# A change to a kernel

A Trainium2 kernel in raw Bass for eight cores. Each change is traced through the code before it is run; then its result is given, and at the end why.

## The reference

~~~python
import math
import jax, jax.numpy as jnp
from jax import lax
import numpy as np
D_MODEL = 2048
BATCH = 8
SEQ = 2048
DEPTH = 1
CHUNK = 64
N_META = 16
E_CONV = D_MODEL // 2
E_SSM = D_MODEL // 2
CONV_WIDTH = 31
SSM_GROUP = 16
SSM_STATE = 64
N_SSM_GROUPS = E_SSM // SSM_GROUP
NORM_EPS = 1e-6
LN_EPS = 1e-5
DT_MIN = 1e-3
DT_MAX = 1e-1
IN_SPLITS = (E_CONV, E_CONV, E_CONV, E_SSM, E_SSM, D_MODEL, D_MODEL)
IN_WIDTH = sum(IN_SPLITS)
kernel_name = "gated_conformer_s5_hybrid_block"
def _rmsnorm(x, gain):
    x32 = x.astype(jnp.float32)
    y = x32 * lax.rsqrt(jnp.mean(x32 * x32, axis=-1, keepdims=True) + NORM_EPS)
    return (y * gain.astype(jnp.float32)).astype(x.dtype)
def _layernorm(x, gain, bias):
    x32 = x.astype(jnp.float32)
    mu = jnp.mean(x32, axis=-1, keepdims=True)
    var = jnp.mean(jnp.square(x32 - mu), axis=-1, keepdims=True)
    y = (x32 - mu) * lax.rsqrt(var + LN_EPS)
    return (y * gain.astype(jnp.float32) + bias.astype(jnp.float32)).astype(x.dtype)
def _split_columns(p):
    idx = np.cumsum(IN_SPLITS)[:-1].tolist()
    return jnp.split(p, idx, axis=-1)
def _conformer_conv(v, g, z, dw_w, dw_b, ln_g, ln_b):
    a = v * jax.nn.sigmoid(g)
    a = lax.conv_general_dilated(
        a, dw_w.astype(a.dtype), window_strides=(1,),
        padding=[(CONV_WIDTH - 1, 0)],
        dimension_numbers=("NWC", "WIO", "NWC"),
        feature_group_count=E_CONV) + dw_b
    a = _layernorm(a, ln_g, ln_b)
    a = jax.nn.silu(a)
    return a * jax.nn.silu(z)
def _s5_scan(u, lam_re, lam_im, log_step, b_re, b_im, c_re, c_im, d_skip):
    bsz, L, _ = u.shape
    u32 = u.astype(jnp.float32).reshape(bsz, L, N_SSM_GROUPS, SSM_GROUP)
    lam = lax.complex(jnp.minimum(lam_re.astype(jnp.float32), -1e-4),
                      lam_im.astype(jnp.float32))
    step = jnp.exp(log_step.astype(jnp.float32))[:, None]
    lam_bar = jnp.exp(lam * step)
    b_mat = lax.complex(b_re.astype(jnp.float32), b_im.astype(jnp.float32))
    b_bar = ((lam_bar - 1.0) / lam)[..., None] * b_mat
    bu = jnp.einsum("gph,blgh->blgp", b_bar, u32.astype(jnp.complex64))
    a = jnp.broadcast_to(lam_bar, bu.shape)
    def combine(left, right):
        a_l, b_l = left
        a_r, b_r = right
        return a_r * a_l, a_r * b_l + b_r
    _, states = lax.associative_scan(combine, (a, bu), axis=1)
    c_mat = lax.complex(c_re.astype(jnp.float32), c_im.astype(jnp.float32))
    y = jnp.real(jnp.einsum("ghp,blgp->blgh", c_mat, states))
    y = y + d_skip.astype(jnp.float32).reshape(N_SSM_GROUPS, SSM_GROUP) * u32
    return y.reshape(bsz, L, E_SSM).astype(u.dtype)
def setup_inputs(seed: int = 0) -> dict:
    key = jax.random.key(seed)
    ks = jax.random.split(key, 24)
    f32 = jnp.float32
    nrm = lambda k, shape, scale: jax.random.normal(k, shape, f32) * scale
    n_idx = jnp.arange(SSM_STATE, dtype=f32)
    lam_re = -0.5 + 0.01 * jax.random.normal(ks[10], (N_SSM_GROUPS, SSM_STATE), f32)
    lam_im = math.pi * n_idx[None, :] + 0.01 * jax.random.normal(ks[11], (N_SSM_GROUPS, SSM_STATE), f32)
    log_step = jax.random.uniform(ks[12], (N_SSM_GROUPS,), f32,
                                  math.log(DT_MIN), math.log(DT_MAX))
    return {
        "x": nrm(ks[0], (BATCH, SEQ, D_MODEL), 1.0),
        "meta": nrm(ks[1], (N_META, D_MODEL), 1.0),
        "norm_g": 1.0 + nrm(ks[2], (D_MODEL,), 0.01),
        "w_in": nrm(ks[3], (D_MODEL, IN_WIDTH), D_MODEL ** -0.5),
        "b_gate": nrm(ks[4], (2 * D_MODEL,), 0.01),
        "dw_w": nrm(ks[5], (CONV_WIDTH, 1, E_CONV), CONV_WIDTH ** -0.5),
        "dw_b": nrm(ks[6], (E_CONV,), 0.01),
        "ln_g": 1.0 + nrm(ks[7], (E_CONV,), 0.01),
        "ln_b": nrm(ks[8], (E_CONV,), 0.01),
        "w_conv": nrm(ks[9], (E_CONV, D_MODEL), E_CONV ** -0.5),
        "lam_re": lam_re,
        "lam_im": lam_im,
        "log_step": log_step,
        "b_re": nrm(ks[13], (N_SSM_GROUPS, SSM_STATE, SSM_GROUP), (2 * SSM_GROUP) ** -0.5),
        "b_im": nrm(ks[14], (N_SSM_GROUPS, SSM_STATE, SSM_GROUP), (2 * SSM_GROUP) ** -0.5),
        "c_re": nrm(ks[15], (N_SSM_GROUPS, SSM_GROUP, SSM_STATE), (2 * SSM_STATE) ** -0.5),
        "c_im": nrm(ks[16], (N_SSM_GROUPS, SSM_GROUP, SSM_STATE), (2 * SSM_STATE) ** -0.5),
        "d_skip": nrm(ks[17], (E_SSM,), 1.0),
        "w_glu": nrm(ks[18], (E_SSM, E_SSM), E_SSM ** -0.5),
        "b_glu": nrm(ks[19], (E_SSM,), 0.01),
        "w_ssm": nrm(ks[20], (E_SSM, D_MODEL), E_SSM ** -0.5),
        "w_out": nrm(ks[21], (D_MODEL, D_MODEL), D_MODEL ** -0.5),
        "final_g": 1.0 + nrm(ks[22], (D_MODEL,), 0.01),
    }
def reference(x, meta, norm_g, w_in, b_gate, dw_w, dw_b, ln_g, ln_b, w_conv,
              lam_re, lam_im, log_step, b_re, b_im, c_re, c_im, d_skip,
              w_glu, b_glu, w_ssm, w_out, final_g):
    bsz = x.shape[0]
    h = jnp.concatenate(
        [jnp.broadcast_to(meta[None].astype(x.dtype), (bsz, N_META, D_MODEL)), x], axis=1)
    for _ in range(DEPTH):
        xn = _rmsnorm(h, norm_g)
        proj = jnp.einsum("bld,de->ble", xn, w_in)
        v_c, g_c, z_c, u_s, z_s, gl_c, gl_s = _split_columns(proj)
        y_c = _conformer_conv(v_c, g_c, z_c, dw_w, dw_b, ln_g, ln_b)
        y_s = _s5_scan(u_s, lam_re, lam_im, log_step, b_re, b_im, c_re, c_im, d_skip)
        y_s = jax.nn.gelu(y_s)
        y_s = y_s * jax.nn.sigmoid(jnp.einsum("ble,ef->blf", y_s, w_glu) + b_glu)
        y_s = y_s * jax.nn.silu(z_s)
        gate_c = jax.nn.sigmoid(gl_c + b_gate[:D_MODEL])
        gate_s = jax.nn.sigmoid(gl_s + b_gate[D_MODEL:])
        merged = (gate_c * jnp.einsum("ble,ed->bld", y_c, w_conv)
                  + gate_s * jnp.einsum("ble,ed->bld", y_s, w_ssm))
        h = h + jnp.einsum("bld,de->ble", merged, w_out)
    out = _rmsnorm(h, final_g)
    return out[:, N_META:, :]
~~~

## The kernel

This version passes the check below. Parts that the changes do not touch are left out, as marked.

~~~python
import heapq
import math
from contextlib import ExitStack
import numpy as np
import concourse.bass as bass
import concourse.mybir as mybir
from concourse.bass_utils import run_bass_kernel_spmd
F32 = mybir.dt.float32
BF16 = mybir.dt.bfloat16
AF = mybir.ActivationFunctionType
ALU = mybir.AluOpType
D = 2048
SEQ = 2048
NM = 16
L = SEQ + NM
# ... lines 16 to 21 left out
NORM_EPS = 1e-6
# ... lines 23 to 35 left out
class Buf:
    __slots__ = ("ivs", "ov", "lw", "rd", "psum", "before")
    registry = {}
    def __init__(self, *ivs, psum=False):
        self.ivs, self.psum, self.lw, self.rd, self.before = ivs, psum, [], [], None
        self.ov = [self]
        seen = {id(self)}
        for (r, lo, hi) in ivs:
            lst = Buf.registry.setdefault(r, [])
            for (l2, h2, o) in lst:
                if l2 < hi and lo < h2 and id(o) not in seen:
                    seen.add(id(o))
                    self.ov.append(o)
                    o.ov.append(self)
            lst.append((lo, hi, self))
# ... lines 51 to 53 left out
class Sched:
# ... lines 55 to 57 left out
        self.src = {}
        self.order = {e: [] for e in self.ENG}
    def op(self, eng, fns, dur, reads=(), writes=(), prio=50, dsrc=None, nbytes=0, margin=0.0, after=(),
           tab=None, parts=()):
        o = Op()
        o.eng, o.dur, o.prio, o.dsrc, o.nbytes, o.margin = eng, dur, prio, dsrc, nbytes, margin
        o.fns = fns if isinstance(fns, list) else [fns]
        o.seq, o.tab = len(self.ops), tab
        deps = {}
        for b in reads:
            for v in b.ov:
                for p in v.lw:
                    deps[p.seq] = p
                if v.psum:
                    for p in v.rd:
                        if p.eng != eng:
                            deps[p.seq] = p
        for b in writes:
            for v in b.ov:
                for p in v.lw:
                    deps[p.seq] = p
                for p in v.rd:
                    deps[p.seq] = p
        for b in parts:
            if b.before is None or b.rd:
                b.before = {p.seq: p for v in b.ov for p in v.lw + v.rd}
                b.lw, b.rd = [], []
            else:
                for v in b.ov:
                    if v is not b:
                        b.before.update((p.seq, p) for p in v.lw + v.rd)
            deps.update(b.before)
        for p in after:
            deps[p.seq] = p
        for b in reads:
            b.rd.append(o)
        for b in writes:
            b.lw, b.rd, b.before = [o], [], None
        for b in parts:
            b.lw.append(o)
        o.deps = [p for p in deps.values() if p is not o]
        self.ops.append(o)
        return o
# ... lines 101 to 254 left out
    def resolve(self, sems):
        self.esrc = {e: Src(sems(e)) for e in self.ENG if e != "sp"}
# ... lines 257 to 259 left out
        for _, o in self.log:
# ... lines 261 to 276 left out
            for s, (v, p) in sorted(need.items(), key=lambda kv: -kv[1][1].seq):
                if kn.get(s, 0) >= v:
                    continue
                waits.append((s.sem, v))
# ... lines 281 to 297 left out
            self.prog[e].append((waits, o, sig))
    def emit(self, name, eng):
        for waits, o, sig in self.prog[name]:
            for sem, v in waits:
                eng.wait_ge(sem, v)
# ... lines 303 to 307 left out
def build():
    nc = bass.Bass("TRN2", target_bir_lowering=False)
    Buf.registry = {}
    S = Sched()
# ... lines 312 to 315 left out
    final_g = din("final_g", [D])
# ... lines 317 to 322 left out
    w_out = din("w_out", [2, 128, 16384])
# ... lines 324 to 333 left out
    m_scr = scratch("m_scr", [16, 128, 1024])
    es = ExitStack()
    with es:
        def sb(name, cols, dt):
            return es.enter_context(nc.sbuf_tensor(name, [128, cols], dt))
        XM = sb("XM", 16 * L, BF16)
        CY = sb("CY", 32768, BF16)
        WS = sb("WS", 16384, BF16)
        ST = sb("ST", 22320, BF16)
# ... lines 343 to 346 left out
        ps2 = [es.enter_context(nc.psum_tensor(f"ps{i}", [128, 1024], F32)) for i in range(4)]
        ps = [ps2[j // 2][:, (j % 2) * 512:(j % 2 + 1) * 512] for j in range(8)]
        psB = [Buf(psum=True) for _ in range(8)]
        def sems(name):
            return es.enter_context(nc.semaphore("s_" + name))
        def view(region, lo, nbytes, dt=BF16):
            ap = REG[region][:, lo // 2:(lo + nbytes) // 2] if region != "SM" else REG[region][:, lo // 4:(lo + nbytes) // 4]
            if region != "SM" and dt is F32:
                ap = ap.bitcast(F32)
            return ap
        def tile(region, lo, nbytes, dt=BF16):
            return view(region, lo, nbytes, dt), Buf((region, lo, lo + nbytes))
        def act(out_, in_, func, bias=0.0, scale=1.0, accum=None, n=512, reads=(), writes=(), **kw):
            kw["tab"] = {AF.Sqrt: "sqrt", AF.Exp: "exp", AF.Ln: "exp", AF.Sin: "silu", AF.Tanh: "silu", AF.Silu: "silu",
                         AF.Sigmoid: "sigmoid", AF.Gelu_apprx_tanh: "gelu"}.get(func)
            if accum is None:
                f = lambda e: e.activation(out=out_, in_=in_, func=func, bias=bias, scale=scale)
            else:
                f = lambda e: e.activation(out=out_, in_=in_, func=func, bias=bias, scale=scale, accum_out=accum)
            return S.op("act", f, 0.22 + n / 1200.0, reads, writes, **kw)
        def tt(out_, in0, in1, op, n=512, rate=0.96, reads=(), writes=(), eng="dve", **kw):
            d = 0.15 + n / (rate * 1000.0) if eng == "dve" else 0.3 + n * 2.2e-3
            return S.op(eng, lambda e: e.tensor_tensor(out=out_, in0=in0, in1=in1, op=op), d, reads, writes, **kw)
        def ts(out_, in0, s1, s2, op0, op1=None, n=512, rate=0.96, reads=(), writes=(), eng="dve", **kw):
            d = 0.15 + n / (rate * 1000.0)
            if op1 is None:
                f = lambda e: e.tensor_scalar(out=out_, in0=in0, scalar1=s1, scalar2=None, op0=op0)
            else:
                f = lambda e: e.tensor_scalar(out=out_, in0=in0, scalar1=s1, scalar2=s2, op0=op0, op1=op1)
            return S.op(eng, f, d, reads, writes, **kw)
        def stt(out_, in0, scalar, in1, op0, op1, n=512, reads=(), writes=(), **kw):
            return S.op("dve", lambda e: e.scalar_tensor_tensor(out=out_, in0=in0, scalar=scalar, in1=in1, op0=op0,
                                                                op1=op1), 0.15 + n / 960.0, reads, writes, **kw)
        def cp(eng, out_, in_, n=512, rate=0.96, reads=(), writes=(), **kw):
# ... lines 381 to 383 left out
        def recip(out_, in_, n, reads, writes, **kw):
            return S.op("dve", lambda e: e.reciprocal(out=out_, in_=in_), 0.15 + n * 6.7e-3, reads, writes, **kw)
        def mms(lst, n, reads, writes, **kw):
            def mk(a):
                if len(a) == 5:
                    return lambda e: e.matmul(a[0], a[1], a[2], start=a[3], stop=a[4])
                return lambda e: e.matmul(a[0], a[1], a[2], start=a[3], stop=a[4], tile_position=a[5])
            return S.op("pe", [mk(a) for a in lst], len(lst) * max(n / 2400.0 + 0.003, 0.11), reads, writes, **kw)
        def transposes(lst, reads, writes, **kw):
            def mk(a):
                return lambda e: e.transpose(a[0], a[1], a[2])
            return S.op("pe", [mk(a) for a in lst], len(lst) * 0.117, reads, writes, **kw)
        def dma(q, pairs, src, nbytes, reads=(), writes=(), packets=0, store=False, **kw):
            def mk(o, i):
                return lambda e: e.dma_start(out=o, in_=i, allow_slow_non_contiguous=True)
            op = S.op(q, [mk(o, i) for o, i in pairs], (0.45 if q == "sp" else 0.55) * len(pairs), reads, writes,
                      dsrc=src, nbytes=nbytes, **kw)
            pk = packets or 128
            size = nbytes / pk
            op.weight = max(15.0, (0.0394 if q == "pool" else 0.0388) * size if size > 700 else 28.0 if size > 400 else 15.0)
            op.work = pk * op.weight / 16000.0
            op.store = store
            return op
        sm_o = [0]
        def smt(n):
            lo = sm_o[0]
            sm_o[0] += 4 * n
            assert sm_o[0] <= 3072, sm_o[0]
            return tile("SM", lo, 4 * n, F32)
# ... lines 413 to 415 left out
        jp, jpB = tile("ST", 0, 512, F32)
        jf, jfB = tile("ST", 512, 512, F32)
        jg, jgB = tile("ST", 1024, 512, F32)
# ... lines 419 to 424 left out
        PAR = {}
# ... lines 426 to 433 left out
            return tile("CY", lo, nbytes, dt)
# ... lines 435 to 452 left out
        pieces = [tile("ST", o_piece + i * PIECE, PIECE) for i in range(NPIECE)]
        piece_n = [0]
        cpiece = [tile("ST", o_piece + i * PCB, PCB) for i in range(NPC_)]
# ... lines 456 to 467 left out
        Lre, LreB = tile("ST", o_pw, 64 * POWN * 4, F32)
        Lim, LimB = tile("ST", o_pw + 64 * POWN * 4, 64 * POWN * 4, F32)
        wsl = [tile("WS", i * 4096, 4096) for i in range(8)]
        def wload(slot, src_ap, prio, n=2048, k=16, **kw):
# ... lines 472 to 475 left out
        XMv = XM[:, :].rearrange("p (k t) -> p k t", k=16)
# ... lines 477 to 488 left out
        P_MAIN = 40
        def proj(wv, wB, lc, rhs, n, xb, bank, prio=P_MAIN, nk=16, halves=2):
# ... lines 491 to 501 left out
            return tile("ST", lo, 4 * n, F32)
# ... lines 503 to 511 left out
        ts(sgn, sg0, 64.0, None, ALU.is_ge, n=1, reads=(sg0B,), writes=(sgnB,), prio=P5)
# ... lines 513 to 519 left out
        ts(mk1, mk0, MAGIC, MAGIC, ALU.add, ALU.subtract, n=16, reads=(mk0B,), writes=(mk1B,), prio=P5)
        tt(mask16, mk0, mk1, ALU.is_equal, n=16, reads=(mk0B, mk1B), writes=(maskB,), prio=P5)
        s5p, s5pB = tile("ST", o_t + 512, 768, F32)
# ... lines 523 to 528 left out
        def powers(aft):
# ... lines 530 to 534 left out
            t2, t2B = s5t(64)
# ... lines 536 to 547 left out
            MG, MGB = tile("ST", o_y + 2560, 4352, F32)
            kt, ktB = tile("ST", o_c, 4 * POWN, F32)
# ... lines 550 to 582 left out
        XQ = [[tile("CY", i * CHB + q * (CHB // 4), CHB // 4, F32) for q in range(4)] for i in range(3)]
        o_sq = 3 * CHB
        sqt = [tile("CY", o_sq + i * (CHB // 4), CHB // 4, F32) for i in range(2)]
        part, partB = tile("CY", o_sq + CHB // 2, 16 * NC, F32)
        ssm = [tile("CY", o_sq + CHB // 2 + 16 * NC + i * 8 * NC, 8 * NC, F32) for i in range(1)] * 2
        rst = [tile("ST", o_y + i * 4 * NC, 4 * NC, F32) for i in range(2)]
        assert o_sq + CHB // 2 + 24 * NC <= 65536
        ones_f, onesfB = tile("ST", o_t, 512, F32)
# ... lines 591 to 597 left out
        def x_load(j):
            for q in range(4):
                t, b = XQ[j % 3][q]
                eng = "act" if j == 0 and q % 2 else "sp"
# ... lines 602 to 606 left out
        def x_chunk(j):
            px = 2 + j / 100
            bk = 2 + j % 4
            if j < 2:
                for q in range(4):
                    t, b = XQ[j % 3][q]
                    s_, sB = sqt[q % 2]
# ... lines 614 to 619 left out
            else:
                for q in range(4):
                    t, b = XQ[j % 3][q]
                    s_, sB = (part, partB) if q == 0 else sqt[q % 2]
# ... lines 624 to 630 left out
            r_, rB = rst[j % 2]
# ... lines 632 to 658 left out
        ths = [tile("ST", o_th + i * 4 * NC, 4 * NC, F32) for i in range(3)]
# ... lines 660 to 662 left out
        def wnext(i, prio, ahead=None):
# ... lines 664 to 685 left out
        def u(m):
            wv, wB, _ = wnext(m, 28, 2)
# ... lines 688 to 698 left out
        for _, j, m in sorted((max(t_j[j] + 6, t_m[m]), j, m) for j in range(8) for m in range(4)):
# ... lines 700 to 705 left out
            return tile("CY", lo, nbytes, dt)
# ... lines 707 to 722 left out
        KSs = [tile("ST", o_k + i * 960, 960) for i in range(2)]
        Y2 = [tile("ST", o_y + i * 4096, 4096) for i in range(2)]
# ... lines 725 to 733 left out
        def s5_mats(m):
# ... lines 735 to 740 left out
            bc, bcB = bcp[m % 2]
# ... lines 742 to 745 left out
            kw = dict(n=128, prio=P5B)
# ... lines 747 to 802 left out
        def s5_block(m):
# ... lines 804 to 813 left out
            for gp in range(4):
                tb, tbB = tabs[gp % 2]
                t4 = tb.rearrange("p (g b c) -> p g b c", g=2, b=2)
# ... lines 817 to 829 left out
                for gg in range(2):
                    g = 2 * gp + gg
                    G = 8 * m + g
                    pv, pB, _ = pair()
                    mms([(pv[:, 0, 0:257], V3[:, g, :], u3[:, g, 0:257], True, True),
                         (pv[:, 1, 0:257], Vs3[:, g, :], u3[:, g, 0:257], True, True)], 257, (VB, VsB, u2B), pB, prio=10)
                    t_, tB = gt[g % 2]
                    t3 = t_.rearrange("p (b c) -> p b c", b=2)
                    v_, vB = gv[g % 2]
# ... lines 839 to 855 left out
        A2 = [tile("ST", o_x + i * 4160, 4160) for i in range(2)]
        c2_, c2B_ = tile("ST", o_c, 4096)
        TZ = [tile("WS", 24576 + i * 2560, 2560) for i in range(3)]
        CB_t = [tile("CY", m * 4096, 4096) for m in range(8)]
        YS_t = [tile("CY", 32768 + m * 4096, 4096) for m in range(8)]
        cscB = [Buf() for _ in range(8)]
        tz_n = [0]
        def conv(m):
# ... lines 864 to 868 left out
            for gp in range(4):
# ... lines 870 to 879 left out
                for gg in range(2):
                    g = 2 * gp + gg
                    act(c3[:, g, :], ps[bk][:, gg * 256:gg * 256 + 256], AF.Identity, scale=0.5,
                        bias=PAR["dwb"][:, 8 * m + g:8 * m + g + 1], n=256, reads=(psB[bk], psmB), parts=(c2B_,),
# ... lines 884 to 907 left out
        for mm in range(16):
            wv, wB, _ = wload(mm % 4, w_main[24 + mm], 31)
# ... lines 910 to 920 left out
        mean = [tile("ST", 6144 + n * 2048, 2048, F32) for n in range(4)]
        rstd = [tile("ST", 14336 + n * 2048, 2048, F32) for n in range(4)]
        sq, sqB = tile("ST", 22528, 8192)
        sq3 = sq.rearrange("p (m t) -> p m t", m=8)
        lnt = [tile("ST", 30720 + i * 2048, 2048, F32) for i in range(3)]
# ... lines 926 to 946 left out
        zr = [tile("ST", 36864 + i * 2048, 2048) for i in range(3)]
        zr_n = [0]
        zr += [tile("ST", 8192 + i * 2048, 2048) for i in range(7)]
# ... lines 950 to 956 left out
        for h in range(2):
            for m in range(8):
                z_, zB = z_load(8 + m, h, PL)
                for n in (2 * h, 2 * h + 1):
# ... lines 961 to 963 left out
                    tt(l_, c_, mean[n][0], ALU.subtract, reads=(CBq[m][n], mean[n][1]), writes=(lB,), prio=PL)
                    tt(l_, l_, rstd[n][0], ALU.mult, reads=(lB, rstd[n][1]), writes=(lB,), prio=PL)
                    act(l_, l_, AF.Silu, bias=PAR["lnb"][:, m:m + 1], scale=PAR["lng"][:, m:m + 1], reads=(lB, psmB),
# ... lines 967 to 971 left out
        for m in range(0, 8, 2):
            S.op("act", [lambda e, a=YS_t[i][0]: e.activation(out=a, in_=a, func=AF.Gelu_apprx_tanh) for i in (m, m + 1)], 3.9,
                 (YS_t[m][1], YS_t[m + 1][1]), (YS_t[m][1], YS_t[m + 1][1]), prio=14.5, tab="gelu", after=(lne,))
        gg = [tile("ST", 22528 + i * 1024, 1024) for i in range(8)]
        bgh, bghB = smt(8)
        ts(bgh, PAR["bglu"], 0.5, None, ALU.mult, n=8, reads=(psmB,), writes=(bghB,), prio=20)
        wg = []
        for i in range(8):
            t, b = tile("WS", 16384 + i * 2048, 2048)
            dma("pool", [(t, w_glu[i])], f"wg{i}", 128 * 4096, (), (b,), prio=32)
            wg.append((t.rearrange("p (k n) -> p k n", k=8), b))
        for n in range(4):
            h = n // 2
            for m in range(8):
                wv, wB = wg[m]
                bk = main_bank()
                proj(wv, wB, 0, lambda k: YSv[:, k, n * 512:(n + 1) * 512], 512,
                     [YSq[k][n] for k in range(8)], bk, nk=8, halves=1)
                act(gg[m][0], ps[bk], AF.Tanh, scale=0.5, bias=bgh[:, m:m + 1], reads=(psB[bk], bghB), writes=(gg[m][1],),
                    prio=3)
            for m in range(8):
                stt(YSv[:, m, n * 512:(n + 1) * 512], gg[m][0], 1.0, YSv[:, m, n * 512:(n + 1) * 512], ALU.add, ALU.mult,
                    reads=(YSq[m][n], gg[m][1]), writes=(YSq[m][n],), prio=4)
            if n % 2:
                for m in range(8):
# ... lines 997 to 1007 stand in the diff
        all_n = [0]
        def any_bank():
            b = all_n[0] % 8
            all_n[0] += 1
            return b
        gst_n = [0]
        def gslot():
            gst_n[0] += 1
            return gst[(gst_n[0] - 1) % 7]
        T3, T2, T4 = [view("ST", lo, 8192).rearrange("p (k t) -> p k t", k=8) for lo in (30720, 0, 8192)]
        TB = [[Buf(("ST", lo + i * 4096, lo + i * 4096 + 4096)) for i in range(2)] for lo in (30720, 0, 8192)]
        def xq(n, q):
            v = XMv[:, 4 * q:4 * q + 4, 2 * n * NC:(2 * n + 2) * NC].rearrange("p k (j c) -> p k j c", j=2)[:, :, :, 2:NC]
            return v, [XB[2 * n][q], XB[2 * n + 1][q]]
        def token_sums(h):
            n0, n1 = 2 * h, 2 * h + 1
            t4 = lambda t, i: t[:, 4 * i:4 * i + 4, :].rearrange("p k (j c) -> p k j c", j=2)
            kw = dict(n=2048, rate=1.92, prio=4.5)
            for i in range(2):
                (b11, r11), (b12, r12), (b21, r21), (b22, r22) = xq(n0, i), xq(n1, i), xq(n0, 2 + i), xq(n1, 2 + i)
                tt(t4(T3, i), b22, b12, ALU.subtract, reads=r22 + r12, writes=(TB[0][i],), **kw)
            for i in range(2):
                (b11, r11), (b12, r12), (b21, r21), (b22, r22) = xq(n0, i), xq(n1, i), xq(n0, 2 + i), xq(n1, 2 + i)
                tt(t4(T2, i), t4(T3, i), b11, ALU.add, reads=r11 + [TB[0][i]], writes=(TB[1][i],), **kw)
            for i in range(2):
                (b11, r11), (b12, r12), (b21, r21), (b22, r22) = xq(n0, i), xq(n1, i), xq(n0, 2 + i), xq(n1, 2 + i)
                tt(b12, b12, b11, ALU.subtract, reads=r11 + r12, writes=r12, **kw)
            for i in range(2):
                (b11, r11), (b12, r12), (b21, r21), (b22, r22) = xq(n0, i), xq(n1, i), xq(n0, 2 + i), xq(n1, 2 + i)
                tt(t4(T4, i), b21, t4(T2, i), ALU.subtract, reads=r21 + [TB[1][i]], writes=(TB[2][i],), **kw)
        marks = []
        gset = []
        for i in range(2):
            lo = 16384 * i
            w = [tile("WS", lo + 4096 * e, 4096) for e in range(3)]
            v = [t.rearrange("p (k n) -> p k n", k=16) for t, _ in w]
            hb = [[Buf(("WS", lo + 4096 * e + 2048 * u_, lo + 4096 * e + 2048 * u_ + 2048)) for u_ in range(2)] for e in range(2)]
            sums = [tile("WS", lo + 12288 + 2048 * e, 2048) for e in range(2)]
            gset.append((v, [b for _, b in w], hb, [t.rearrange("p (k n) -> p k n", k=8) for t, _ in sums], [b for _, b in sums]))
        def product(bk, wv, wB, rhs, rB, first):
            def mk(k):
                return lambda e: e.matmul(ps[bk], wv[:, k, :], rhs(k), start=first and k == 0, stop=k == 7, skip_group_check=True)
            return S.op("pe", [mk(k) for k in range(8)], 8 * 0.2157, [wB] + rB, (psB[bk],), prio=P_MAIN)
# ... lines 1051 to 1057 stand in the diff
            dma("sp", [(m_scr[j][:, q * 512:q * 512 + 512], mt)], f"ms{(2 * j + q) % 4}", 128 * 1024, (mB,), (mscB[j][q],), prio=5,
                store=True)
        def branch(h, j, q, br_, g, b3, brB):
            n = 2 * h + q
            sv, sB = ((CBv, CBq), (YSv, YSq))[br_]
            bk = any_bank()
            proj(b3[:, br_ * 8:br_ * 8 + 8, :], brB, 0, lambda k: sv[:, k, n * 512:(n + 1) * 512], 512,
                 [sB[k][n] for k in range(8)], bk, nk=8, halves=1)
            stt(g[0], ps[bk], 1.0 - 0.5 * br_, g[0], ALU.mult, ALU.mult, reads=(psB[bk], g[1]), writes=(g[1],), prio=3)
        def gate(g, src, sB, br_, j):
            act(g[0], src, AF.Sigmoid, bias=PAR["bgate"][:, 16 * br_ + j:16 * br_ + j + 1], reads=(sB, psmB), writes=(g[1],), prio=3)
        for h in range(2):
            n0, n1 = 2 * h, 2 * h + 1
            for j in range(16):
                t_ = 16 * h + j
                (wc, ws_, b3), (wcB, wsB, brB), ((wc0B, wc1B), (ws0B, ws1B)), (s1, s2), (s1B, s2B) = gset[t_ % 2]
                for e, src in ((0, w_main[40 + 2 * j]), (1, w_main[41 + 2 * j]), (2, w_br[j])):
                    dma("pool", [((wc, ws_, b3)[e], src.rearrange("p (k n) -> p k n", k=16))], f"g{t_ % 2}{e}", 128 * 2048 * 4, (),
                        ((wcB, wsB, brB)[e],), prio=33)
                if j == 0:
                    for q in range(2):
                        n = 2 * h + q
                        gs = []
                        for br_, (wv, wB) in enumerate(((wc, wcB), (ws_, wsB))):
                            bk = any_bank()
                            proj(wv, wB, 0, rt(n), 512, xrt(n), bk)
                            g = gslot()
                            gate(g, ps[bk], psB[bk], br_, j)
                            gs.append(g)
# ... lines 1087 to 1090 left out
                    continue
                kw = dict(n=1024, rate=1.92, prio=8)
                a11, a12, a21, a22 = wc[:, 0:8, :], wc[:, 8:16, :], ws_[:, 0:8, :], ws_[:, 8:16, :]
# ... lines 1094 to 1096 left out
                ba, bb, bc = any_bank(), any_bank(), any_bank()
# ... lines 1098 to 1105 left out
                tt(gc0[0], ps[bb], gc0[0], ALU.add, reads=(psB[bb], gc0[1]), writes=(gc0[1],), prio=3)
                gate(gc0, gc0[0], gc0[1], 0, j)
                product(ba, s2, s2B, tk(T2), TB[1], False)
                cp("act", gc1[0], ps[ba], reads=(psB[ba],), writes=(gc1[1],), prio=2.5)
                product(bc, s1, s1B, xk(n1, 0), rq(n1, 0), True)
                product(ba, a21, ws0B, tk(T3), TB[0], False)
                cp("act", gs1[0], ps[ba], reads=(psB[ba],), writes=(gs1[1],), prio=2.5)
                tt(gs1[0], ps[bc], gs1[0], ALU.add, reads=(psB[bc], gs1[1]), writes=(gs1[1],), prio=3)
                gate(gs1, gs1[0], gs1[1], 1, j)
                branch(h, j, 0, 0, gc0, b3, brB)
                product(ba, a22, ws1B, tk(T4), TB[2], False)
                gate(gs0, ps[ba], psB[ba], 1, j)
                branch(h, j, 1, 1, gs1, b3, brB)
                product(bc, a12, wc1B, xk(n1, 1), rq(n1, 1), False)
                tt(gc1[0], ps[bc], gc1[0], ALU.add, reads=(psB[bc], gc1[1]), writes=(gc1[1],), prio=3)
                gate(gc1, gc1[0], gc1[1], 0, j)
                branch(h, j, 0, 1, gs0, b3, brB)
                merge(h, j, 0, gc0, gs0)
                branch(h, j, 1, 0, gc1, b3, brB)
                merge(h, j, 1, gc1, gs1)
        CYk = CY[:, :].rearrange("p (k t) -> p k t", k=16)
        WOv = [CYk[:, :, 0:1024], XMv[:, :, 1032:2056]]
        WOB = []
        for n in range(4):
            rs = []
            for q in range(4):
                if n < 2:
                    rs.append(Buf(*[("CY", k * 4096 + n * 1024, k * 4096 + n * 1024 + 1024) for k in range(4 * q, 4 * q + 4)]))
                else:
                    lo = 1032 + (n - 2) * 512
                    rs.append(Buf(*[("XM", (k * L + lo) * 2, (k * L + lo + 512) * 2) for k in range(4 * q, 4 * q + 4)]))
            WOB.append(rs)
        for n in range(4):
            src = w_out[n // 2].rearrange("p (k t) -> p k t", k=16)[:, :, (n % 2) * 512:(n % 2) * 512 + 512]
            for q in range(4):
# ... lines 1141 to 1268 stand in the diff
        for _, o in S.log:
            if o.dsrc is not None:
                last[id(o.ev[0])] = o.ev
        with nc.allow_non_contiguous_dma(reason="small parameter layouts"):
            with nc.Block() as block:
                @block.sync
                def _(e):
                    S.emit("sp", e)
                    for src, v in last.values():
                        e.wait_ge(src.sem, v)
                @block.tensor
                def _(e):
                    S.emit("pe", e)
                @block.scalar
                def _(e):
                    S.emit("act", e)
                @block.vector
                def _(e):
                    S.emit("dve", e)
                @block.gpsimd
                def _(e):
                    S.emit("pool", e)
    nc._sched = S
    return nc
def lay_out(p):
# ... lines 1294 to 1336 left out
    bc = np.stack([np.concatenate(a, 0) for a in ((br, bi), (bi, br), (cr, ci), (ci, cr))])
# ... lines 1338 to 1366 left out
~~~

## The check

Each version is built for the chip and then run in the instruction-level simulator with its race detector on. The run must end, and the outputs must be finite and agree with the reference within bounds. A version can fail by a data race, a semaphore race, a deadlock, NaN or inf, wrong values, a read of memory that it has not written, or a refusal by the build. The simulator fills memory that was never written with NaN and refuses most reads of bytes that still belong to an earlier tile. The race detector takes semaphore waits and drains, with what follows from them, as order. Queue order serves between TensorE's matmuls and transposes, except in the row-tile case below; on another engine it does not order a compute instruction's write after an earlier compute instruction's read, whatever the distance. It also counts as data races, when nothing orders them, two engines on one PSUM bank and 32-partition quadrant, reads included; two matmuls from different row tiles of one tiling mode into one bank and quadrant; and two Pool instructions in which different Q7 cores both read or both write the same 16 partitions, the cores being counted from each operand's start partition. A wait on an engine's compute instruction covers its earlier compute instructions. Most reads of SBUF or PSUM bytes last written under another tensor's name are refused, padding included.

## Change 1, to the kernel above

~~~diff
--- before.py
+++ after.py
@@ -997,11 +997,8 @@
                     z_, zB = z_load(m, h, 4)
                     ys = YSv[:, m, h * 1024:(h + 1) * 1024]
                     zm = tt(ys, ys, z_, ALU.mult, n=1024, rate=1.92, reads=(YSq[m][n - 1], YSq[m][n], zB), writes=(YSq[m][n - 1], YSq[m][n]), prio=4)
-        MG0 = ST[:, 0:16384].rearrange("p (k t) -> p k t", k=16)
-        MGv = [MG0, XMv[:, :, 0:1024]]
-        MGB_ = [[[Buf((("ST", j * 2048 + q * 1024, j * 2048 + q * 1024 + 1024) if h == 0 else
-                       ("XM", j * L * 2 + q * 1024, j * L * 2 + q * 1024 + 1024))) for q in range(2)] for j in range(16)]
-                for h in range(2)]
+        MGx = XMv[:, :, 0:1024]
+        MGB_ = [[Buf(("XM", j * L * 2 + q * 1024, j * L * 2 + q * 1024 + 1024)) for q in range(2)] for j in range(16)]
         mscB = [[Buf() for _ in range(2)] for _ in range(16)]
         mst = [tile("ST", 38912 + i * 1024, 1024) for i in range(4)]
         gst = [tile("ST", lo, 2048, F32) for lo in (22528, 24576, 26624, 28672, 16384, 18432, 20480)]
@@ -1051,7 +1048,7 @@
         def merge(h, j, q, g0, g1):
             (a, aB), (b, bB) = g0, g1
             if h:
-                marks.append(tt(MGv[1][:, j, q * 512:q * 512 + 512], a, b, ALU.add, reads=(aB, bB), writes=(MGB_[1][j][q],), prio=3))
+                marks.append(tt(MGx[:, j, q * 512:q * 512 + 512], a, b, ALU.add, reads=(aB, bB), writes=(MGB_[j][q],), prio=3))
                 return
             mt, mB = mst[(2 * j + q) % 4]
             tt(mt, a, b, ALU.add, reads=(aB, bB), writes=(mB,), prio=3)
@@ -1141,128 +1138,210 @@
                 dma("pool", [(WOv[n // 2][:, 4 * q:4 * q + 4, (n % 2) * 512:(n % 2) * 512 + 512], src[:, 4 * q:4 * q + 4, :])],
                     f"wo{n}{q}", 128 * 4 * 512 * 4, (), (WOB[n][q],), prio=34, packets=512,
                     after=(marks[2 + 3 * (4 * n + q)],) if n < 2 else ())
-        fg, fgB = tile("ST", 32768, 8192, F32)
-        dma("sp", [(fg, final_g.partition_broadcast(128))], "fg", 128 * 8192, (), (fgB,), prio=6)
+        fg, fgB = tile("WS", 24576, 8192, F32)
+        fg4 = fg.rearrange("p (n t) -> p n t", n=4)
+        dma("sp", [(fg, final_g.partition_broadcast(128))], "fg", 128 * 8192, (), (fgB,), prio=6.5)
         CYf = CY[:, :].bitcast(F32).rearrange("p (k t) -> p k t", k=16)
         ht = []
+        v_ = view("ST", 38912, 4096, F32).rearrange("p (n t) -> p n t", n=2)
+        ht.append((v_, Buf(("ST", 38912, 43008)), [Buf(("ST", 38912 + 2048 * u_, 40960 + 2048 * u_)) for u_ in range(2)]))
         for i in range(8):
-            if i < 4:
-                v_, b_ = tile("WS", i * 8192, 8192, F32)
-                ht.append((v_.rearrange("p (n t) -> p n t", n=4), b_))
-            else:
-                k0 = (i - 4) * 4
-                ht.append((CYf[:, k0:k0 + 4, 512:1024], Buf(*[("CY", (k0 + n) * 4096 + 2048, (k0 + n) * 4096 + 4096)
-                                                             for n in range(4)])))
-        jk = [tile("ST", 40960 + i * 1024, 1024) for i in range(2)]
-        fst = []
-        for i in range(8):
-            v_, b_ = smt(8)
-            fst.append((v_, b_))
+            iv = [("CY", (2 * i + u_) * 4096 + 2048, (2 * i + u_) * 4096 + 4096) for u_ in range(2)]
+            ht.append((CYf[:, 2 * i:2 * i + 2, 512:1024], Buf(*iv), [Buf(v) for v in iv]))
+        jk = [tile("ST", 36864 + i * 1024, 1024) for i in range(2)]
+        jk_n = [0]
+        fst = [smt(8) for _ in range(8)]
         xp = x.rearrange("(c j) d -> j c d", j=8)
         op_ = out.rearrange("(c j) d -> j c d", j=8)
-        blocks = [(j % 8, hf) for j in range(4, 12) for hf in range(2)]
-        def o_load(i):
-            j, hf = blocks[i]
-            v_, b_ = ht[i % 8]
-            dma("sp", [(v_, xp[j, 128 * hf:128 * hf + 128, :].rearrange("c (n t) -> c n t", n=4))], f"ht{i % 8}",
-                128 * 8192, (), (b_,), prio=6)
-        def o_mm(i, n):
-            j, hf = blocks[i]
-            h = j // 4
-            v_, b_ = ht[i % 8]
-            c0 = (j % 4) * 256 + 128 * hf
+        A_ = []
+        for c in range(4):
+            A_.append([[(MGx[:, 8 * kh:8 * kh + 8, c * 256 + hf * 128:c * 256 + hf * 128 + 128],
+                         Buf(*[("XM", (k * L + c * 256 + hf * 128) * 2, (k * L + c * 256 + hf * 128 + 128) * 2)
+                               for k in range(8 * kh, 8 * kh + 8)])) for kh in range(2)] for hf in range(2)])
+        So = [[(lambda tb: (tb[0].rearrange("p (k n) -> p k n", k=8), tb[1]))(tile("ST", 24576 + 6144 * i + 2048 * e, 2048))
+               for e in range(3)] for i in range(2)]
+        To = []
+        for reg, lo in (("ST", 0), ("WS", 0)):
+            t_ = [view(reg, lo + 8192 * e, 8192).rearrange("p (k t) -> p k t", k=8) for e in range(3)]
+            tb_ = [[Buf((reg, lo + 8192 * e + 4096 * i, lo + 8192 * e + 4096 * i + 4096)) for i in range(2)] for e in range(3)]
+            To.append((t_, tb_))
+        def wo(n, k):
+            return WOv[n // 2][:, k, (n % 2) * 512:(n % 2) * 512 + 512]
+        def out_sums(g):
+            n0, n1 = 2 * g, 2 * g + 1
+            (t3, t2, t4), (t3B, t2B, t4B) = To[g]
+            wq = lambda n, q: WOv[g][:, 4 * q:4 * q + 4, (n % 2) * 512:(n % 2) * 512 + 512]
+            kw = dict(n=2048, rate=1.92, prio=4.5)
+            cut = lambda t, i: t[:, 4 * i:4 * i + 4, :]
+            for i in range(2):
+                tt(cut(t3, i), wq(n1, 2 + i), wq(n1, i), ALU.subtract, reads=(WOB[n1][2 + i], WOB[n1][i]), writes=(t3B[i],), **kw)
+            for i in range(2):
+                tt(cut(t2, i), cut(t3, i), wq(n0, i), ALU.add, reads=(t3B[i], WOB[n0][i]), writes=(t2B[i],), **kw)
+            for i in range(2):
+                tt(wq(n1, i), wq(n1, i), wq(n0, i), ALU.subtract, reads=(WOB[n0][i],), writes=(WOB[n1][i],), **kw)
+            for i in range(2):
+                tt(cut(t4, i), wq(n0, 2 + i), cut(t2, i), ALU.subtract, reads=(t2B[i], WOB[n0][2 + i]), writes=(t4B[i],), **kw)
+        ht_n = [0]
+        held = {}
+        def o_load(p, hf, g):
+            i = ht_n[0] % 9
+            ht_n[0] += 1
+            held[p, hf, g] = i
+            j = (p + 4) % 8
+            dma("sp", [(ht[i][0], xp[j, 128 * hf:128 * hf + 128, 1024 * g:1024 * g + 1024].rearrange("c (n t) -> c n t", n=2))],
+                f"ht{i}", 128 * 4096, (), (ht[i][1],), prio=6)
+        def hv(p, hf, n):
+            v, _, b = ht[held[p, hf, n // 2]]
+            return v[:, n % 2, :], b[n % 2]
+        def o_add(p, hf, n, bk):
+            v, b = hv(p, hf, n)
+            tt(v, ps[bk], v, ALU.add, reads=(psB[bk], b), writes=(b,), prio=3)
+        def o_square(p, hf, n):
+            v, b = hv(p, hf, n)
+            s_, sB = fst[(2 * p + hf) % 8]
+            jk_n[0] += 1
+            jt, jB = jk[jk_n[0] % 2]
+            act(jt, v, AF.Square, accum=s_[:, n:n + 1], reads=(b,), writes=(jB, sB), prio=3)
+        def o_mms(p, hf, n, bk, lo=0, hi=512):
+            c = p % 4
+            for kh in range(2):
+                a, aB = A_[c][hf][kh]
+                mms([(ps[bk][:, 0:hi - lo], a[:, k, :], wo(n, 8 * kh + k)[:, lo:hi], kh == 0 and k == 0, kh == 1 and k == 7)
+                     for k in range(8)], hi - lo, WOB[n][2 * kh:2 * kh + 2] + [aB], (psB[bk],), prio=P_MAIN)
+        def o_plain(p, hf, n):
             bk = any_bank()
-            for hh in range(2):
-                mms([(ps[bk], MGv[h][:, k, c0:c0 + 128], WOv[n // 2][:, k, (n % 2) * 512:(n % 2) * 512 + 512], k == 0,
-                      k == 15) for k in range(8 * hh, 8 * hh + 8)], 512,
-                    WOB[n][2 * hh:2 * hh + 2] + [MGB_[h][k][(j % 4) // 2] for k in range(8 * hh, 8 * hh + 8)], (psB[bk],), prio=P_MAIN)
-            tt(v_[:, n, :], ps[bk], v_[:, n, :], ALU.add, reads=(psB[bk], b_), writes=(b_,), prio=3)
-            s_, sB = fst[i % 8]
-            jt, jB = jk[n % 2]
-            act(jt, v_[:, n, :], AF.Square, accum=s_[:, n:n + 1], reads=(b_,), writes=(jB, sB), prio=3)
-        def o_last(i):
-            j, hf = blocks[i]
-            v_, b_ = ht[i % 8]
-            s_, sB = fst[i % 8]
-            fg4 = fg.rearrange("p (n t) -> p n t", n=4)
+            o_mms(p, hf, n, bk)
+            o_add(p, hf, n, bk)
+            o_square(p, hf, n)
+        def o_rows(p):
+            (a11, b11), (a12, b12), (a21, b21), (a22, b22) = A_[p % 4][0] + A_[p % 4][1]
+            (s1, s1B), (s2, s2B), (s4, s4B) = So[p % 2]
+            kw = dict(n=1024, rate=1.92, prio=5)
+            tt(s1, a21, a22, ALU.add, reads=(b21, b22), writes=(s1B,), **kw)
+            tt(s2, s1, a11, ALU.subtract, reads=(s1B, b11), writes=(s2B,), **kw)
+            tt(a21, a11, a21, ALU.subtract, reads=(b11, b21), writes=(b21,), **kw)
+            tt(s4, a12, s2, ALU.subtract, reads=(b12, s2B), writes=(s4B,), **kw)
+        def o_quad(p, g):
+            n0, n1 = 2 * g, 2 * g + 1
+            (a11, b11), (a12, b12), (a21, b21), (a22, b22) = A_[p % 4][0] + A_[p % 4][1]
+            (s1, s1B), (s2, s2B), (s4, s4B) = So[p % 2]
+            (t3, t2, t4), (t3B, t2B, t4B) = To[g]
+            ba, bb, bc = any_bank(), any_bank(), any_bank()
+            def prod(bk, a, aB, rhs, rB, first):
+                def mk(k):
+                    return lambda e: e.matmul(ps[bk], a[:, k, :], rhs(k), start=first and k == 0, stop=k == 7, skip_group_check=True)
+                S.op("pe", [mk(k) for k in range(8)], 8 * 0.2157, [aB] + rB, (psB[bk],), prio=P_MAIN)
+            w_ = lambda n, kh: (lambda k: wo(n, 8 * kh + k))
+            t_ = lambda t: (lambda k: t[:, k, :])
+            prod(ba, a11, b11, w_(n0, 0), WOB[n0][0:2], True)
+            o_add(p, 0, n0, ba)
+            prod(bb, a12, b12, w_(n0, 1), WOB[n0][2:4], True)
+            o_add(p, 0, n0, bb)
+            o_square(p, 0, n0)
+            prod(ba, s2, s2B, t_(t2), t2B, False)
+            o_add(p, 0, n1, ba)
+            prod(bc, s1, s1B, w_(n1, 0), WOB[n1][0:2], True)
+            prod(ba, a21, b21, t_(t3), t3B, False)
+            o_add(p, 1, n1, ba)
+            o_add(p, 1, n1, bc)
+            o_square(p, 1, n1)
+            prod(ba, a22, b22, t_(t4), t4B, False)
+            o_add(p, 1, n0, ba)
+            o_square(p, 1, n0)
+            prod(bc, s4, s4B, w_(n1, 1), WOB[n1][2:4], False)
+            o_add(p, 0, n1, bc)
+            o_square(p, 0, n1)
+        def o_fin(p, hf):
+            j = (p + 4) % 8
+            s_, sB = fst[(2 * p + hf) % 8]
+            tt(s_[:, 4:6], s_[:, 0:2], s_[:, 2:4], ALU.add, n=2, reads=(sB,), writes=(sB,), prio=3)
+            tt(s_[:, 6:7], s_[:, 4:5], s_[:, 5:6], ALU.add, n=1, reads=(sB,), writes=(sB,), prio=3)
+            act(s_[:, 6:7], s_[:, 6:7], AF.Sqrt, bias=NORM_EPS, scale=1.0 / D, n=1, reads=(sB,), writes=(sB,), prio=3)
+            recip(s_[:, 7:8], s_[:, 6:7], 1, (sB,), (sB,), prio=3)
+            for g in range(2):
+                i = held[p, hf, g]
+                v, b, _ = ht[i]
+                stt(v, v, s_[:, 7:8], fg4[:, 2 * g:2 * g + 2, :], ALU.mult, ALU.mult, n=1024, reads=(b, sB, fgB), writes=(b,), prio=4)
+                dma("sp", [(op_[j, 128 * hf:128 * hf + 128, 1024 * g:1024 * g + 1024].rearrange("c (n t) -> c n t", n=2), v)],
+                    f"ht{i}", 128 * 4096, (b,), (), prio=5)
+        def o_last(p, hf):
+            j = (p + 4) % 8
+            s_, sB = fst[(2 * p + hf) % 8]
             dst = op_[j, 128 * hf:128 * hf + 128, :].rearrange("c (n t) -> c n t", n=4)
-            h, c0 = j // 4, (j % 4) * 256 + 128 * hf
             parts = [(0, 0, 512), (1, 0, 512), (2, 0, 512), (3, 0, 256), (3, 256, 512)]
-            bs, sbs = [Buf() for _ in parts], [Buf() for _ in parts]
+            vs = [hv(p, hf, n)[0][:, lo:hi] for n, lo, hi in parts]
+            bs = [hv(p, hf, 0)[1], hv(p, hf, 1)[1], hv(p, hf, 2)[1], hv(p, hf, 3)[1], Buf()]
+            sbs = [Buf() for _ in parts]
             pre, preB = smt(4)
-            for p, (n, lo, hi) in enumerate(parts):
+            for n in range(2):
+                tt(vs[n], vs[n], fg4[:, n, :], ALU.mult, reads=(bs[n], fgB), writes=(bs[n],), prio=4.2)
+            tt(pre[:, 0:1], s_[:, 0:1], s_[:, 1:2], ALU.add, n=1, reads=(sB,), writes=(preB,), prio=3)
+            for q in range(2, 5):
+                n, lo, hi = parts[q]
                 bk = any_bank()
-                vp, w = v_[:, n, lo:hi], hi - lo
-                for hh in range(2):
-                    mms([(ps[bk][:, 0:w], MGv[h][:, k, c0:c0 + 128], WOv[n // 2][:, k, (n % 2) * 512 + lo:(n % 2) * 512 + hi],
-                          k == 0, k == 15) for k in range(8 * hh, 8 * hh + 8)], w,
-                        WOB[n][2 * hh:2 * hh + 2] + [MGB_[h][k][(j % 4) // 2] for k in range(8 * hh, 8 * hh + 8)], (psB[bk],),
-                        prio=P_MAIN)
-                tt(vp, ps[bk][:, 0:w], vp, ALU.add, n=w, reads=(psB[bk], b_), writes=(bs[p],), prio=3)
-                jt, jB = jk[p % 2]
-                act(jt[:, 0:w], vp, AF.Square, accum=s_[:, p:p + 1], n=w, reads=(bs[p],), writes=(jB, sbs[p]), prio=3)
-                if p < 3:
-                    tt(vp, vp, fg4[:, n, :], ALU.mult, reads=(bs[p], fgB), writes=(bs[p],), prio=4)
-                if p == 1:
-                    tt(pre[:, 0:1], s_[:, 0:1], s_[:, 1:2], ALU.add, n=1, reads=sbs[0:2], writes=(preB,), prio=3)
-                elif p == 2:
+                o_mms(p, hf, n, bk, lo, hi)
+                w = hi - lo
+                tt(vs[q], ps[bk][:, 0:w], vs[q], ALU.add, n=w, reads=(psB[bk], bs[min(q, 3)]), writes=(bs[q],), prio=3)
+                jk_n[0] += 1
+                jt, jB = jk[jk_n[0] % 2]
+                act(jt[:, 0:w], vs[q], AF.Square, accum=s_[:, q:q + 1], n=w, reads=(bs[q],), writes=(jB, sbs[q]), prio=3)
+                if q == 2:
+                    tt(vs[q], vs[q], fg4[:, n, :], ALU.mult, reads=(bs[q], fgB), writes=(bs[q],), prio=4)
                     tt(pre[:, 1:2], pre[:, 0:1], s_[:, 2:3], ALU.add, n=1, reads=(preB, sbs[2]), writes=(preB,), prio=3)
-                elif p == 3:
+                elif q == 3:
                     tt(pre[:, 0:1], pre[:, 1:2], s_[:, 3:4], ALU.add, n=1, reads=(preB, sbs[3]), writes=(preB,), prio=3)
                     ts(pre[:, 2:3], pre[:, 0:1], 1.0 / D, NORM_EPS, ALU.mult, ALU.add, n=1, reads=(preB,), writes=(preB,),
                        prio=3)
             act(s_[:, 6:7], s_[:, 4:5], AF.Sqrt, bias=pre[:, 2:3], scale=1.0 / D, n=1, reads=(sbs[4], preB), writes=(sB,),
                 prio=3)
             recip(s_[:, 7:8], s_[:, 6:7], 1, (sB,), (sB,), prio=3)
-            for p in (3, 4):
-                n, lo, hi = parts[p]
-                vp = v_[:, n, lo:hi]
-                stt(vp, vp, s_[:, 7:8], fg4[:, n, lo:hi], ALU.mult, ALU.mult, n=hi - lo, reads=(bs[p], sB, fgB), writes=(bs[p],),
-                    prio=3)
+            for q in (3, 4):
+                n, lo, hi = parts[q]
+                stt(vs[q], vs[q], s_[:, 7:8], fg4[:, n, lo:hi], ALU.mult, ALU.mult, n=hi - lo, reads=(bs[q], sB, fgB),
+                    writes=(bs[q],), prio=3)
             for n, eng in ((0, "act"), (1, "act"), (2, "dve")):
-                vp = v_[:, n, :]
                 if eng == "act":
-                    act(vp, vp, AF.Copy, scale=s_[:, 7:8], reads=(bs[n], sB), writes=(bs[n],), prio=3)
+                    act(vs[n], vs[n], AF.Copy, scale=s_[:, 7:8], reads=(bs[n], sB), writes=(bs[n],), prio=3)
                 else:
-                    ts(vp, vp, s_[:, 7:8], None, ALU.mult, reads=(bs[n], sB), writes=(bs[n],), prio=4)
-            dma("sp", [(dst[:, 3, :], v_[:, 3, :])], "hl3", 128 * 2048, (bs[3], bs[4]), (), prio=5)
+                    ts(vs[n], vs[n], s_[:, 7:8], None, ALU.mult, reads=(bs[n], sB), writes=(bs[n],), prio=4)
+            dma("sp", [(dst[:, 3, :], hv(p, hf, 3)[0])], "hl3", 128 * 2048, (bs[3], bs[4]), (), prio=5)
             for n, eng in ((0, "act"), (2, "sp"), (1, "act")):
-                dma(eng, [(dst[:, n, :], v_[:, n, :])], f"hl{n}", 128 * 2048, (bs[n],), (), prio=5)
-        def o_fin(i):
-            j, hf = blocks[i]
-            v_, b_ = ht[i % 8]
-            s_, sB = fst[i % 8]
-            tt(s_[:, 4:6], s_[:, 0:2], s_[:, 2:4], ALU.add, n=2, reads=(sB,), writes=(sB,), prio=3)
-            tt(s_[:, 6:7], s_[:, 4:5], s_[:, 5:6], ALU.add, n=1, reads=(sB,), writes=(sB,), prio=3)
-            act(s_[:, 6:7], s_[:, 6:7], AF.Sqrt, bias=NORM_EPS, scale=1.0 / D, n=1, reads=(sB,), writes=(sB,), prio=3)
-            recip(s_[:, 7:8], s_[:, 6:7], 1, (sB,), (sB,), prio=3)
-            stt(v_, v_, s_[:, 7:8], fg.rearrange("p (n t) -> p n t", n=4), ALU.mult, ALU.mult, n=2048,
-                reads=(b_, sB, fgB), writes=(b_,), prio=4)
-            dma("sp", [(op_[j, 128 * hf:128 * hf + 128, :].rearrange("c (n t) -> c n t", n=4), v_)], f"ht{i % 8}",
-                128 * 8192, (b_,), (), prio=5)
-        FIRST = 8
-        for i in range(8):
-            o_load(i)
-        for q in range(4):
-            dma("sp", [(MG0[:, 4 * q:4 * q + 4, :], m_scr[4 * q:4 * q + 4].rearrange("k p t -> p k t"))], f"mg{q}", 128 * 8192,
-                [b for k in range(4 * q, 4 * q + 4) for b in mscB[k]], [b for k in range(4 * q, 4 * q + 4) for b in MGB_[0][k]],
-                prio=7, packets=512)
-        for i in range(FIRST):
-            for n in range(2):
-                o_mm(i, n)
-        for i in range(FIRST):
-            for n in range(2, 4):
-                o_mm(i, n)
-            o_fin(i)
-            if i + 8 < 16:
-                o_load(i + 8)
-        for i in range(FIRST, 15):
-            for n in range(4):
-                o_mm(i, n)
-            o_fin(i)
-            if i + 8 < 16:
-                o_load(i + 8)
-        o_last(15)
+                dma(eng, [(dst[:, n, :], vs[n])], f"hl{n}", 128 * 2048, (bs[n],), (), prio=5)
+        seq = [(0, 0), (1, 0), (2, 0), (0, 1), (1, 1), (2, 1)] + [(p, g) for p in range(3, 8) for g in range(2)]
+        for p, g in seq:
+            for hf in range(2):
+                o_load(p, hf, g)
+            if g == 0 and p:
+                o_rows(p)
+            if p == 0 or (p, g) == (7, 1):
+                for hf in range(2):
+                    if (p, hf) == (7, 1):
+                        o_last(p, hf)
+                        continue
+                    for n in (2 * g, 2 * g + 1):
+                        o_plain(p, hf, n)
+                    if g:
+                        o_fin(p, hf)
+            else:
+                o_quad(p, g)
+                if g:
+                    for hf in range(2):
+                        o_fin(p, hf)
+            if p == 0:
+                out_sums(g)
+            if (p, g) == (6, 1):
+                src = w_out[1].rearrange("p (k t) -> p k t", k=16)[:, :, 512:1024]
+                for q in range(2):
+                    dma("pool", [(WOv[1][:, 4 * q:4 * q + 4, 512:1024], src[:, 4 * q:4 * q + 4, :])], f"wo3{q}", 128 * 4 * 512 * 4, (),
+                        (WOB[3][q],), prio=34, packets=512)
+            if (p, g) == (7, 0):
+                a21, b21 = A_[3][1][0]
+                dma("sp", [(a21, m_scr[0:8, :, 896:1024].rearrange("k p t -> p k t"))], "mg4", 128 * 2048,
+                    [b for k in range(8) for b in mscB[k]], (b21,), prio=5, packets=1024)
+            if g and p < 4:
+                c = p
+                dma("sp", [(MGx[:, :, c * 256:c * 256 + 256], m_scr[:, :, c * 256:c * 256 + 256].rearrange("k p t -> p k t"))],
+                    f"mg{c}", 128 * 8192, [b for k in range(16) for b in mscB[k]], [b for v in A_[c] for _, b in v], prio=7, packets=2048)
         S.schedule()
         S.resolve(sems)
         last = {}
~~~

### Trace

**Step 1. The diff, hunk by hunk.**
- Hunk 1: drops `MG0` (ST 0..32768) and keeps only `MGx` (XM columns 0..1023). `MGB_` loses its h index.
- Hunk 2: for h = 1, `merge` writes `MGx`. For h = 0 it still stores to `m_scr` through `mst`.
- Hunk 3, placement: `fg` moves to WS 24576..32768. There are nine 4 KiB `ht` slots (one in ST 38912..43008, eight in CY upper halves), and `jk` sits at ST 36864..38912. New are `A_` (XM views), `So` (ST 24576..36864) and `To` (ST 0..24576 and WS 0..24576).
- Hunk 3, compute: `out_sums`, `o_rows` and `o_quad` (three banks), with `o_plain`, `o_fin` and `o_last` rewritten.
- Hunk 3, traffic: reloads `wo30`, `wo31`, `mg0..mg3`, `mg4`; new semaphore sources are `ht8` and `mg4`.

**Step 2. Product algebra.** `A_[c][0] + A_[c][1]` unpacks as a11, a12 (hf 0) and a21, a22 (hf 1). With B11 = (n0, kh0), B12 = (n1, kh0), B21 = (n0, kh1), B22 = (n1, kh1):
- `out_sums`: t3 = B22−B12, t2 = t3+B11, B12 becomes B12−B11, t4 = B21−t2.
- `o_rows`: s1 = a21+a22, s2 = s1−a11, a21 becomes a11−a21, s4 = a12−s2.
- Bank ba holds P1 = a11·B11, added to (0,n0); bb = a12·B21 is added to the same tile, giving C11.
- ba += s2·t2, added to (0,n1). ba += a21'·t3, added to (1,n1), then bc = s1·(B12−B11) is added, giving C22.
- ba += a22·t4 is P1+P6+P7−P4 = C21, added to (1,n0). bc += s4·B22, added to (0,n1), gives C12.

All four blocks match Winograd's form. B22 lives in quarters 2 and 3 of n1, which `out_sums` does not change.

**Step 3. PSUM.** Is the half-finished ba read safely? `prod` lists `(psB[bk],)` as a write, so it depends on every reader in `psB[bk].rd`. `o_add` reads `psB[bk]`. Thus each later product waits for the add before it. Only the first product into ba or bc has `start`. The Trainium skill's PSUM page says a later matmul without the flag adds where the bit is set, that a start clears only its own bank, and that a synchronised read inside a group is allowed. ba, bb, bc are three consecutive values of `any_bank`, so they are distinct.

**Step 4. Does any plain product meet altered operands?**
- p = 0 runs plain and has no `o_rows` (`if g == 0 and p`). Its g = 0 and g = 1 products precede `out_sums(0)` and `out_sums(1)` respectively.
- (7,1) is plain on n = 2, 3. B12 of n = 3 was altered. After (6,1) `wo3{q}` rewrites q = 0, 1 from `w_out[1]` columns 512..1023, the same source slice as the first load. (7,0) uses only n = 0, 1, where the altered form is wanted.
- a21 of c = 3 was altered by `o_rows(7)`. After (7,0), `m_scr[0:8, :, 896:1024]` rewrites it; 3·256+128 = 896 agrees. Its write of `b21` waits for the quad's reader.

**Step 5. MGx reuse.** p = 0..3 are j = 4..7, the h = 1 merges; p = 4..7 are j = 0..3, from `m_scr`. Block c = p is reloaded after (p,1): c = 0 after (0,1), c = 3 after (3,1). Writes cover all four `A_[c]` buffers, so `a21` and its readers are waited for. `A_` intervals `(k * L + c * 256 + hf * 128) * 2` overlap the `MGB_` intervals, so the first `o_rows` sees the merges. Reads of `mscB` cover all 32 stores, so the DRAM read follows the writes.

**Step 6. `ht` slots.** Loads by number: (0,0) 0,1; (1,0) 2,3; (2,0) 4,5; (0,1) 6,7; (1,1) 8,0; (2,1) 1,2; (3,0) 3,4. Is slot 0 free at (1,1)? `o_fin(0,0)` was traced at (0,1), and its store reads `b`, which the new load writes. Slot 2 at (2,1) follows `o_fin(1,0)`; slot 4 at (3,0) follows `o_fin(2,0)`. A middle case, (5,0), takes 2,3: held by (2,1) and (3,0), both finished. At the end (7,0) takes 28,29 mod 9 = 1,2 and (7,1) takes 3,4, distinct. Each slot's load, store and next load form a chain, so the shared `ht{i}` semaphore has one transfer in flight.

**Step 7. Second use of `wo30` and `wo31`.** Could an old wait be met by the new increment? The reload writes `WOB[3][q]`, whose `lw` is the DVE subtraction and whose `rd` holds the quad products. The subtraction itself waited for the DMA and for the plain readers. Old waits lie behind the reload.

**Step 8. New regions over old ones.**
- `To[0]`, at ST 0..24576, covers T2, T4 and `gst`; `TB` and `gst` are registered Bufs.
- `So` ends at 24576+12288 = 36864, `jk` at 38912, `ht[0]` at 43008. ST has 22320·2 = 44640 bytes.
- `To[1]` ends at 24576 in WS and `fg` at 32768 = 16384·2.
- `op` gathers `lw` and `rd` from everything in `b.ov`, so later writers wait for the gate phase. SM use is unchanged: eight times 8 words plus `pre`.

`So[p % 2]`: p = 1 uses 1, p = 2 uses 0, and p = 3 rewrites 1 after (1,1).

**Step 9. `o_last`.** q = 4 adds into columns 256..511 with only `bs[3]` as read; the overlapping whole-slot Buf still supplies the load. Its write goes to a fresh `Buf()`, later named by the square, the `stt` and the store. Squares 2..4 write `s_` columns under `sbs`, not `sB`. Old readers of those columns of slot 7 are from `o_fin(3,1)` on DVE; the squares wait for a much later DVE add, and a wait on an engine's compute instruction covers its earlier compute instructions. The early multiply of n = 0, 1 writes the Buf that their squares read. `pre` reads `sB`, which those squares wrote.

**Step 10. Closures and shapes.** `prod` calls `rhs(k)` at emission, but `w_` and `t_` bind n, kh and t as parameters. `fg4[:, 2g:2g+2, :]` and `ht` are both [128, 2, 512]. The reload is [128, 16, 256] on both sides. DVE takes bf16 SBUF inputs all starting at partition 0; each `o_add` has one PSUM input.

**Step 11. What is not visible.** The scheduler and much of `resolve` are left out, as is the total of semaphores; two more are added. Extra bf16 rounding enters through s and t sums, but it touches only the projection added to h in fp32.

**Step 12. Weighing.** No fault emerged. The riskiest access is the plain (7,1) product on data that were altered in place. It is closed by the `wo3{q}` and `mg4` reloads, whose writes name `WOB[3][q]` and `b21`. The remaining doubt is rounding and the unseen resolver. The forecast is a pass.

Verdict before the run: it passes the check (chance of passing: 87 in 100).

### Result

The version passed the check.

## Why change 1 passed

A near version gave wrong values:

~~~text
output 0 (8, 2048, 2048): relative error 7.873e-02 (under 2e-2 is asked for); farthest at (2, 1099, 1960): -2.079791784286499 for -0.06388328224420547
~~~

From that version to this one:

~~~diff
--- before.py
+++ after.py
@@ -1309,6 +1309,4 @@
                 dma(eng, [(dst[:, n, :], vs[n])], f"hl{n}", 128 * 2048, (bs[n],), (), prio=5)
         seq = [(0, 0), (1, 0), (2, 0), (0, 1), (1, 1), (2, 1)] + [(p, g) for p in range(3, 8) for g in range(2)]
-        out_sums(0)
-        out_sums(1)
         for p, g in seq:
             for hf in range(2):
@@ -1330,4 +1328,15 @@
                     for hf in range(2):
                         o_fin(p, hf)
+            if p == 0:
+                out_sums(g)
+            if (p, g) == (6, 1):
+                src = w_out[1].rearrange("p (k t) -> p k t", k=16)[:, :, 512:1024]
+                for q in range(2):
+                    dma("pool", [(WOv[1][:, 4 * q:4 * q + 4, 512:1024], src[:, 4 * q:4 * q + 4, :])], f"wo3{q}", 128 * 4 * 512 * 4, (),
+                        (WOB[3][q],), prio=34, packets=512)
+            if (p, g) == (7, 0):
+                a21, b21 = A_[3][1][0]
+                dma("sp", [(a21, m_scr[0:8, :, 896:1024].rearrange("k p t -> p k t"))], "mg4", 128 * 2048,
+                    [b for k in range(8) for b in mscB[k]], (b21,), prio=5, packets=1024)
             if g and p < 4:
                 c = p
~~~

The weak place is that two kinds of operand are changed in place. `out_sums` overwrites B12 (`wq(n1, i)`) with B12−B11, and `o_rows` overwrites a21 with a11−a21. The quad products want these forms; plain products need the originals.

The code keeps this right with `if p == 0: out_sums(g)`, which follows the plain products of p = 0. After (6,1), the `wo3{q}` loads restore n = 3. After (7,0), `mg4` restores `A_[3][1][0]` before `o_last`. Each load names its buffer as a write, so earlier readers are waited for.

The near version called `out_sums(0)` and `out_sums(1)` first and had neither reload. Its message names (2, 1099, 1960). Row 1099 is 8·137+3, so j = 3, p = 7; 137 is at least 128, so hf = 1; column 1960 lies in n = 3. That is the plain tile of `o_last(7, 1)`, where the first contraction half (k = 0..7) of both the activations (a21) and the weights (B12) was altered: finite but wrong. By the code, p = 0 also read altered B12 for n = 1 and n = 3, (7,1) with hf = 0 read altered B12 for n = 3, and `o_last(7, 1)` read altered a21 for n = 2; the message does not single these out.

The deciding rule comes from the code: where a plain product needs the original of an operand altered in place, the operand must be restored, or used before the change.

On a chip. No chip run of this version is shown, and a pass in the simulator leaves that open.

The trace in hindsight. The forecast was right. Step 4 decided it, and the near version's farthest element falls in the (7,1) case it examined.

Step 8 is false in "covers T2, T4 and `gst`": `To[0]` ends at ST 24576, so it meets only four of the seven `gst` slots (16384, 18432, 20480, 22528). The slots at 24576, 26624 and 28672 lie under `So`, as does most of T3. Those overlaps are still registered through `Buf`.

Step 9's "much later DVE add" and step 7's wait order lean on the left-out scheduler and resolver. The pass settles step 11's doubts on rounding and the resolver for this simulated run.

To carry over. When a Winograd-style change forms sums in place, list every plain product that still reads those operands, and check that each runs before the change or after a reload that names the same buffer.
